# A change to a kernel

A Trainium2 kernel in Tile for eight cores. Each change is traced through the code before it is run; then its result is given, and at the end why.

## The inputs

From the reference program:

~~~python
D_MODEL = 1024
BATCH = 1
SEQ = 256
DEPTH = 2
CHUNK = 64
N_EVEN = (DEPTH + 1) // 2
N_ODD = DEPTH // 2
EPS = 1e-6
ADA_SCALE = 0.5
MIX_WIDTH = D_MODEL
POOL_WIDTH = MIX_WIDTH // 2
POOL_WINDOWS = (2, 4, 8, 16)
N_POOL = len(POOL_WINDOWS)
POOL_GROUP = POOL_WIDTH // N_POOL
S5_WIDTH = MIX_WIDTH - POOL_WIDTH
S5_GROUP = 16
S5_GROUPS = S5_WIDTH // S5_GROUP
S5_STATE = 64
S5_DT_MIN = 1e-3
S5_DT_MAX = 1e-1
M2_INNER = 2 * D_MODEL
M2_HEADDIM = 64
M2_HEADS = M2_INNER // M2_HEADDIM
M2_GROUPS = 8
M2_HPG = M2_HEADS // M2_GROUPS
M2_STATE = 128
M2_CONV = 4
M2_BC = M2_GROUPS * M2_STATE
M2_CONV_DIM = M2_INNER + 2 * M2_BC
M2_PROJ = M2_INNER + M2_CONV_DIM + M2_HEADS
M2_DT_MIN = 1e-3
M2_DT_MAX = 1e-1
FFN_HIDDEN = 2816
N_EXPERTS = 8
TOP_K = 2
EXPERT_HIDDEN = 3584
kernel_name = "hybrid_pool_s5_ssd_moe_streaming_trunk"
~~~

The reference program's inputs, by name, type and shape, before any split over the cores:

~~~text
x: bfloat16 [1, 256, 1024]
c: bfloat16 [1, 1024]
ada_w: bfloat16 [2, 1024, 6144]
ada_b: bfloat16 [2, 6144]
norm_g: bfloat16 [2, 4, 1024]
mix_w_in: bfloat16 [1, 1024, 1024]
pool_w: bfloat16 [1, 4, 128, 128]
pool_scale: bfloat16 [1, 512]
s5_lam_re: bfloat16 [1, 32, 64]
s5_lam_im: bfloat16 [1, 32, 64]
s5_log_step: bfloat16 [1, 32]
s5_b_re: bfloat16 [1, 32, 64, 16]
s5_b_im: bfloat16 [1, 32, 64, 16]
s5_c_re: bfloat16 [1, 32, 16, 64]
s5_c_im: bfloat16 [1, 32, 16, 64]
s5_d: bfloat16 [1, 512]
s5_w_glu: bfloat16 [1, 512, 512]
mix_w_out: bfloat16 [1, 1024, 1024]
ffn_w_gate: bfloat16 [1, 1024, 2816]
ffn_w_up: bfloat16 [1, 1024, 2816]
ffn_w_down: bfloat16 [1, 2816, 1024]
m2_w_in: bfloat16 [1, 1024, 6176]
m2_conv_w: bfloat16 [1, 4, 4096]
m2_conv_b: bfloat16 [1, 4096]
m2_dt_bias: bfloat16 [1, 32]
m2_a_log: bfloat16 [1, 32]
m2_d: bfloat16 [1, 32]
m2_norm_g: bfloat16 [1, 2048]
m2_w_out: bfloat16 [1, 2048, 1024]
moe_w_router: bfloat16 [1, 1024, 8]
moe_b_router: bfloat16 [1, 8]
moe_w_gate: bfloat16 [1, 8, 1024, 3584]
moe_w_up: bfloat16 [1, 8, 1024, 3584]
moe_w_down: bfloat16 [1, 8, 3584, 1024]
~~~

## The kernel

This version passes the check below. Parts that the changes do not touch are left out, as marked.

~~~python
import contextlib
import math
import ml_dtypes
import numpy as np
import concourse.bass as bass
from concourse import mybir
from concourse.kernels.custom_comms.mesh import (
    tile_mesh_allgather_device,
    tile_mesh_alltoall_device,
)
F32 = mybir.dt.float32
BF16 = mybir.dt.bfloat16
I32 = mybir.dt.int32
U32 = mybir.dt.uint32
AF = mybir.ActivationFunctionType
OP = mybir.AluOpType
AX = mybir.AxisListType
PSUM = bass.MemoryType.PSUM
RG = [list(range(8))]
P = 128
T = 256
D = 1024
ND = 8
EPS = 1e-6
CAP = 128
MAGIC = 12582912.0
def input_shard_spec():
    A = ("core_a", "core_b", "hbm")
# ... lines 29 to 68 left out
    cf = np.zeros((4, 4 + 512 + 2 + P), np.float32)
# ... lines 70 to 84 left out
    return ca.astype(bf), cb.astype(bf), cf, band.astype(bf), inv, np.arange(8, dtype=np.float32).reshape(8, 1)
def kernel(tc, ins, outs):
# ... lines 87 to 89 left out
    V, S, G, PE, Q = nc.vector, nc.scalar, nc.gpsimd, nc.tensor, nc.sync
# ... lines 91 to 98 left out
    with (
        tc.tile_pool(name="const", bufs=1) as cp,
        tc.tile_pool(name="slots", bufs=17) as sp,
        tc.tile_pool(name="big", bufs=4) as bp,
        tc.tile_pool(name="psum", bufs=8, space=PSUM) as pp,
        contextlib.ExitStack() as stack,
        contextlib.ExitStack() as stack_m,
    ):
        uid = [0]
        def nm(s):
            uid[0] += 1
            return f"{s}_{uid[0]}"
        def ps(shape, dt=F32):
            n = nm("ps")
            return pp.tile(shape, dt, name=n, tag="ps")
        def slot(shape, dt=BF16):
            n = nm("slot")
            return sp.tile(shape, dt, name=n, tag="slot")
        def big(shape, dt=BF16):
            n = nm("big")
            return bp.tile(shape, dt, name=n, tag="big")
        cur = [None]
        def phase(name):
            stack.close()
            cur[0] = stack.enter_context(tc.tile_pool(name=name, bufs=1))
        def keep(shape, dt, name):
            return cp.tile(shape, dt, name=name, tag=name)
        def cst(shape, dt, name):
            return cur[0].tile(shape, dt, name=name, tag=name)
        def wk(shape, dt, tag, bufs=2):
            return cur[0].tile(shape, dt, name=nm(tag), tag=tag, bufs=bufs)
        def uk(shape, dt, tag, bufs=1):
            return cp.tile(shape, dt, name=nm(tag), tag=tag, bufs=bufs)
# ... lines 132 to 134 left out
        def evac(out, in_):
            evac_i[0] += 1
            if evac_i[0] % 2:
                return V.tensor_copy(out=out, in_=in_)
            act_last[0] = S.copy(out=out, in_=in_)
            return act_last[0]
        def in_order(inst, before):
            tc.add_manual_dep(
                inst.ins,
                before.ins.name,
                mybir.DependencyInfo(mybir.DependencyClass.NoSync, mybir.DependencyReason.DATA),
                reason="engine_order",
            )
        def table(func, before):
            t = S.preload_act_table(func)
            in_order(t, before)
            return t
        todo = []
        def later(nbytes, fn):
            todo.append((nbytes, fn))
        def gated(inst, gate):
            if gate is not None:
                tc.add_manual_dep(
                    inst.ins,
                    gate.ins.name,
                    mybir.DependencyInfo(mybir.DependencyClass.Sync, mybir.DependencyReason.DATA),
                    reason="load_gate",
                )
        def release(gate, budget):
            left = budget * 1e6
            while todo and left > 0:
                n, fn = todo.pop(0)
                left -= n
                gated(fn(), gate)
# ... lines 169 to 173 left out
        S.dma_start(out=ca[:], in_=ca_d[:, :])
        S.dma_start(out=lam[:, 0, :], in_=ins["s5_lam_re"][0].rearrange("(k g) p -> k (g p)", k=2))
        S.dma_start(out=lam[:, 1, :], in_=ins["s5_lam_im"][0].rearrange("(k g) p -> k (g p)", k=2))
# ... lines 177 to 188 left out
        G.dma_start(out=sb[:, 0], in_=ins["s5_b_re"][0].rearrange("(k g) p h -> (g p) k h", k=2))
        G.dma_start(out=sb[:, 1], in_=ins["s5_b_im"][0].rearrange("(k g) p h -> (g p) k h", k=2))
        sc = cst([64, 2, 64], BF16, "sc")
        G.dma_start(out=sc[:, 0], in_=ins["s5_c_re"][0].rearrange("g h p -> (g h) p"))
        G.dma_start(out=sc[:, 1], in_=ins["s5_c_im"][0].rearrange("g h p -> (g h) p"))
# ... lines 194 to 203 left out
        G.dma_start(out=r2[0:1, 0:64], in_=ins["s5_d"][:, :])
        G.dma_start(out=r2[0:1, 64:128], in_=ins["pool_scale"][:, :])
# ... lines 206 to 210 left out
        cf = keep([4, 646], F32, "cf")
# ... lines 212 to 257 left out
        ada_a1, ada_b1 = slot([P, 3072]), slot([P, 3072])
# ... lines 259 to 261 left out
        w_ma = slot([P, ND, 512])
# ... lines 263 to 265 left out
        w_mo = slot([P, 2, D])
        later(5e5, lambda: Q.dma_start(out=w_mo[:], in_=ins["m2_w_out"][0].rearrange("(k p) f -> p k f", p=P)))
        wg_v = ins["moe_w_gate"][0, 0].rearrange("(d p) c -> p d c", p=P)
        wu_v = ins["moe_w_up"][0, 0].rearrange("(d p) c -> p d c", p=P)
        wd_v = ins["moe_w_down"][0, 0].rearrange("(k p) f -> p k f", p=P)
        first_pass = {"g": [], "u": [], "d": []}
        def expert_loads(put, store):
            for q in range(7):
                for key, v in (("g", wg_v), ("u", wu_v)):
                    def go(hf, key=key, v=v, q=q):
                        if hf == 0:
                            store[key].append(slot([P, ND, 512]))
                        return Q.dma_start(out=store[key][q][:, hf * 4 : hf * 4 + 4, :], in_=v[:, hf * 4 : hf * 4 + 4, q * 512 : (q + 1) * 512])
                    put(5e5, lambda go=go: go(0))
                    put(5e5, lambda go=go: go(1))
            for q in range(7):
                def god(hf, q=q):
                    if hf == 0:
                        store["d"].append(slot([P, 4, D]))
                    return Q.dma_start(out=store["d"][q][:, hf * 2 : hf * 2 + 2, :], in_=wd_v[:, q * 4 + hf * 2 : q * 4 + hf * 2 + 2, :])
                put(5e5, lambda god=god: god(0))
                put(5e5, lambda god=god: god(1))
        expert_loads(later, first_pass)
        def rsqrt_steps(x_ap, shape, mul, tag, box):
            v = wk(shape, F32, tag + "_v")
            V.tensor_scalar(out=v[:], in0=x_ap, scalar1=mul, scalar2=EPS, op0=OP.mult, op1=OP.add)
            yield
            yi = wk(shape, I32, tag + "_i")
            V.tensor_scalar(out=yi[:], in0=v[:].bitcast(I32), scalar1=1, scalar2=None, op0=OP.logical_shift_right)
            yield
            y = wk(shape, F32, tag + "_y", bufs=4)
            V.tensor_scalar(out=y[:].bitcast(I32), in0=yi[:], scalar1=-1.0, scalar2=float(0x5F3759DF), op0=OP.mult, op1=OP.add)
            yield
            for _ in range(2):
# ... lines 300 to 302 left out
                t2 = wk(shape, F32, tag + "_t2")
                V.scalar_tensor_tensor(out=t2[:], in0=t[:], scalar=-0.5, in1=v[:], op0=OP.mult, op1=OP.mult)
                yield
                y2 = wk(shape, F32, tag + "_y", bufs=4)
                V.scalar_tensor_tensor(out=y2[:], in0=t2[:], scalar=1.5, in1=y[:], op0=OP.add, op1=OP.mult)
                yield
                y = y2
            box.append(y)
        def warm(n):
            o = ps([P, 512])
            for _ in range(n):
                PE.matmul(o[:, 0:384], lhsT=ident, rhs=ca[:, 0:384], start=True, stop=True)
        def transpose(out, in_, idn):
            PE.transpose(out, in_, idn)
        mod = [keep([P, 48], F32, f"mod{l}") for l in range(2)]
        gain = [keep([P, 4, 8], F32, f"gain{l}") for l in range(2)]
        gates = []
        def mod_mul(blocks):
            mp = ps([P, 512])
            for j, w in enumerate(blocks):
                PE.matmul(mp[:, j : j + 1], lhsT=w, rhs=cT[:], start=True, stop=True)
            return mp
        def mod_send(tag, mp, n):
            mine = keep([P, n], F32, "mm" + tag)
            g = V.tensor_copy(out=mine[:], in_=mp[:, 0:n])
            every = keep([P, 8, n], F32, "me" + tag)
            gates.append(g)
            tile_mesh_allgather_device(tc, every[:], mine[:], "R p f -> S p R f", replica_groups=RG)
            return every
        def blocks_of(t, n):
            return [t[:, j * 128 : (j + 1) * 128] for j in range(n)]
        def mod_recv(every, l, lo, n):
            m = mod[l][:, lo : lo + n]
            V.tensor_reduce(out=m, in_=every[:].rearrange("p r f -> p f r"), op=OP.add, axis=AX.X)
            V.tensor_add(out=m, in0=m, in1=adab[:, l, lo : lo + n])
        def norm_scale(l, i):
            V.scalar_tensor_tensor(out=gain[l][:, 2 * i, :], in0=mod[l][:, 8 + 24 * i : 16 + 24 * i], scalar=1.0, in1=ng[:, l, 2 * i, :], op0=OP.add, op1=OP.mult)
        def branch_gate(l, i):
            V.tensor_mul(out=gain[l][:, 2 * i + 1, :], in0=mod[l][:, 16 + 24 * i : 24 + 24 * i], in1=ng[:, l, 2 * i + 1, :])
        manual = tc.manual_schedule(engines={mybir.EngineType.DVE, mybir.EngineType.Activation, mybir.EngineType.PE, mybir.EngineType.Pool})
        stack_m.enter_context(manual)
        MUL, ADD, SUB = OP.mult, OP.add, OP.subtract
        TWO_PI = 6.283185
        cps = ps([P, 512])
        PE.matmul(cps[:, 0:1], lhsT=c_row[:], rhs=ones[0:1, 0:1], start=True, stop=True)
        lp_ = ps([P, 512], BF16)
        for i in range(2):
            transpose(lp_[:, 2 * i : 2 * i + 2], lam[:, i, :], ident[0:2, 0:2])
        cT = keep([P, 1], BF16, "cT")
        cth = keep([P, 2], F32, "cth")
        S.activation(cth[:, 0:1], cps[:, 0:1], AF.Tanh, scale=0.5)
        V.tensor_scalar(out=cth[:, 1:2], in0=cth[:, 0:1], scalar1=0.5, scalar2=0.5, op0=MUL, op1=ADD)
        V.tensor_mul(out=cT[:], in0=cth[:, 1:2], in1=cps[:, 0:1])
        mpa = mod_mul(blocks_of(ada_a, 16))
        sq = cst([P, 16, 2], F32, "sq")
        stp, lr, li, t0, t1, t2, phi, mag, aph, cs_, sn, den, fr, fi, e0, e1 = (sq[:, i, :] for i in range(16))
        S.activation(stp, lst[:], AF.Exp)
        ss = cst([P, 2], F32, "ss")
        xn = big([P, 2, D])
        S.activation(xn[:, 0, :], x_tok[:, 0, :], AF.Square, accum_out=ss[:, 0:1])
        V.tensor_scalar(out=lr, in0=lp_[:, 0:2], scalar1=-1e-4, scalar2=None, op0=OP.min)
        V.tensor_copy(out=li, in_=lp_[:, 2:4])
        V.scalar_tensor_tensor(out=xn[:, 1, :], in0=x_tok[:, 1, :], scalar=1.0, in1=x_tok[:, 1, :], op0=MUL, op1=MUL, accum_out=ss[:, 1:2])
        mine_a = keep([P, 16], F32, "mma")
        V.tensor_copy(out=mine_a[:], in_=mpa[:, 0:16])
        tabs = slot([P, 3, 512], F32)
        ang, rnd, aab = (tabs[:, i, :] for i in range(3))
        trig = slot([P, 2, 512])
        cosT, sinT = trig[:, 0, :], trig[:, 1, :]
        ev_a = keep([P, 8, 16], F32, "mea")
        tile_mesh_allgather_device(tc, ev_a[:], mine_a[:], "R p f -> S p R f", replica_groups=RG)
        for fn in soon_:
            fn()
        def interleave(*gens):
            live = list(gens)
            while live:
                for g in list(live):
                    try:
                        next(g)
                    except StopIteration:
                        live.remove(g)
        def newton(box):
            yield from rsqrt_steps(ss[:], [P, 2], 1.0 / D, "rs0", box)
# ... lines 386 to 403 left out
        box = []
        interleave(newton(box), phases())
        rs0 = box[0]
        S.activation(mag, t0, AF.Exp)
        S.activation(sn, phi, AF.Sin, scale=TWO_PI)
        S.activation(cs_, aph, AF.Sin, scale=-TWO_PI, bias=epsc[:, 1:2])
        for i in range(2):
            gt = V.tensor_scalar(out=xn[:, i, :], in0=x_tok[:, i, :], scalar1=rs0[:, i : i + 1], scalar2=None, op0=MUL)
            if i == 0:
                release(gt, 3.3)
        pt = ps([P, 512], BF16)
        transpose(pt[:, 0:64], r1[:], ident[0:64, 0:64])
        transpose(pt[:, 64:160], r1b[:], ident[0:96, 0:96])
        transpose(pt[:, 160:164], r2[:], ident[0:4, 0:4])
        par = keep([P, 164], F32, "par")
        V.tensor_copy(out=par[:], in_=pt[:, 0:164])
        ng = par[:, 0:64].rearrange("p (l i d) -> p l i d", l=2, i=4)
        adab = par[:, 64:160].rearrange("p (l c) -> p l c", l=2)
        s5d = par[0:64, 160:161]
        psc = par[64:128, 160:161]
        hpzs = []
        for q in range(2):
            hpz = ps([P, 4, T], BF16)
            for dd in range(4):
                for i in range(2):
                    d = 4 * q + dd
                    transpose(hpz[:, dd, i * 128 : (i + 1) * 128], xn[:, i, d * 128 : (d + 1) * 128], ident)
            hpzs.append(hpz)
        bb = cst([P, 6, 2, 16], F32, "bb")
        bbd = cst([P, 4, 64], BF16, "bbd")
        cbd = cst([64, 2, 2, P], BF16, "cbd")
        def bk(ap):
            return ap.unsqueeze(2).to_broadcast([P, 2, 16])
        def table_steps():
            for k in range(2):
                V.tensor_scalar(out=ang[:, k * T : (k + 1) * T], in0=trow, scalar1=phi[:, k : k + 1], scalar2=None, op0=MUL)
                yield
            V.tensor_scalar(out=rnd, in0=ang, scalar1=MAGIC, scalar2=MAGIC, op0=ADD, op1=SUB)
            yield
            V.tensor_sub(out=ang, in0=ang, in1=rnd)
            S.activation(sinT, ang, AF.Sin, scale=TWO_PI)
            yield
            V.scalar_tensor_tensor(out=aab, in0=ang, scalar=-1.0, in1=ang, op0=MUL, op1=OP.max)
            S.activation(cosT, aab, AF.Sin, scale=-TWO_PI, bias=epsc[:, 1:2])
            yield
        def factor_steps():
# ... lines 450 to 475 left out
            for ri in range(2):
                for k in range(2):
                    V.tensor_tensor(
                        out=bbd[:, 2 * ri + k, :].rearrange("p (g h) -> p g h", g=4),
                        in0=bb[:, 4 + ri, k, :].unsqueeze(1).to_broadcast([P, 4, 16]),
                        in1=bmask[:, k, :].unsqueeze(2).to_broadcast([P, 4, 16]),
                        op=MUL,
                    )
            yield
        h0T = big([P, ND, T])
        def h0_steps():
            mod_recv(ev_a, 0, 0, 16)
            yield
            norm_scale(0, 0)
            yield
            for q in range(2):
                for dd in range(4):
                    d = 4 * q + dd
                    if q:
                        S.activation(h0T[:, d, :], hpzs[q][:, dd, :], AF.Identity, bias=m0[:, d : d + 1], scale=g0[:, 0, d : d + 1])
                    else:
                        V.tensor_scalar(out=h0T[:, d, :], in0=hpzs[q][:, dd, :], scalar1=g0[:, 0, d : d + 1], scalar2=m0[:, d : d + 1], op0=MUL, op1=ADD)
                        yield
        m0, g0 = mod[0], gain[0]
        tb_, fs_, hs_ = table_steps(), factor_steps(), h0_steps()
        for _ in range(2):
# ... lines 502 to 507 left out
        for i in range(2):
            for k in range(2):
                V.tensor_tensor(
                    out=cbd[:, i, k, :].rearrange("c (g p) -> c g p", g=2),
                    in0=sc[:, i, :].unsqueeze(1).to_broadcast([64, 2, 64]),
                    in1=cmask[:, k, :].unsqueeze(2).to_broadcast([64, 2, 64]),
                    op=MUL,
                )
# ... lines 516 to 524 left out
        V.tensor_copy(out=bT[:].rearrange("p a b -> p (a b)"), in_=btp[:])
        u5b = cst([64, T], BF16, "u5b")
        V.tensor_copy(out=u5b[:], in_=up[:, 0:T])
        u5s = cst([64, T], F32, "u5s")
        S.copy(out=u5s[:], in_=up[:, 0:T])
        bu = slot([P, 2, 512])
        for ri in range(2):
            b_ = ps([P, 512])
            for k in range(2):
                PE.matmul(b_[:, k * T : (k + 1) * T], lhsT=bT[:, 2 * ri + k, :], rhs=u5b[:], start=True, stop=True)
            (S.copy if ri else V.tensor_copy)(out=bu[:, ri, :], in_=b_[:])
        utp = ps([P, 512])
        for i in range(2):
            for d in range(ND):
                PE.matmul(utp[:, i * 128 : (i + 1) * 128], lhsT=h0T[:, d, i * 128 : (i + 1) * 128], rhs=w_in[:, d, 64:192], start=d == 0, stop=d == ND - 1)
        ut = cst([P, 2, P], BF16, "ut")
        act_last[0] = S.copy(out=ut[:].rearrange("p i c -> p (i c)"), in_=utp[:, 0:256])
        table(AF.Gelu_apprx_tanh, act_last[0])
        pop = ps([P, 512])
# ... lines 544 to 551 left out
        def scan(z, w):
            for k in range(2):
                V.tensor_tensor_scan(
                    out=z[:, k * T : (k + 1) * T],
                    data0=mag[:, k : k + 1].to_broadcast([P, T]),
                    data1=w[:, k * T : (k + 1) * T],
                    initial=0.0,
                    op0=MUL,
                    op1=ADD,
                )
        V.tensor_mul(out=a0, in0=bur, in1=cosT)
        V.tensor_mul(out=a3, in0=bur, in1=sinT)
        V.tensor_mul(out=a1, in0=bui, in1=sinT)
        V.tensor_mul(out=a2, in0=bui, in1=cosT)
        V.tensor_add(out=wr, in0=a0, in1=a1)
        V.tensor_sub(out=wi_, in0=a2, in1=a3)
        scan(zr, wr)
        ctp = ps([P, 4, 64], BF16)
        for i in range(2):
            for k in range(2):
                transpose(ctp[:, 2 * i + k, :], cbd[:, i, k, :], ident[0:64, 0:64])
        cTm = cst([P, 6, 64], BF16, "cTm")
        S.copy(out=cTm[:, 0:2, :], in_=ctp[:, 0:2, :])
        S.activation(cTm[:, 2:4, :], ctp[:, 0:2, :], AF.Copy, scale=-1.0)
        S.activation(cTm[:, 4:6, :], ctp[:, 2:4, :], AF.Copy, scale=-1.0)
        mpb = mod_mul(blocks_of(ada_b0, 32))
        V.tensor_mul(out=pr[:, 0, :], in0=zr, in1=cosT)
        V.tensor_mul(out=pr[:, 2, :], in0=zr, in1=sinT)
        scan(zi, wi_)
        ev_b = mod_send("b", mpb, 32)
        V.tensor_mul(out=pr[:, 1, :], in0=zi, in1=sinT)
        V.tensor_mul(out=pr[:, 3, :], in0=zi, in1=cosT)
        warm(8)
        yp = ps([P, 512])
        n = 0
        for i, wsel in ((0, 0), (2, 2), (1, 1), (3, 2)):
            for k in range(2):
                PE.matmul(yp[0:64, 0:T], lhsT=cTm[:, 2 * wsel + k, :], rhs=pr[:, i, k * T : (k + 1) * T], start=n == 0, stop=n == 7)
                n += 1
        ypre = cst([64, T], F32, "ypre")
        V.scalar_tensor_tensor(out=ypre[:], in0=u5s[:], scalar=s5d, in1=yp[0:64, 0:T], op0=MUL, op1=ADD)
        yg = cst([64, T], BF16, "yg")
        gt = S.activation(yg[:], ypre[:], AF.Gelu_apprx_tanh)
        release(gt, 1.2)
        yga = cst([64, 8, T], BF16, "yga")
        tile_mesh_allgather_device(tc, yga[:], yg[:], "R p f -> S p R f", replica_groups=RG)
        pooled = cst([P, T], BF16, "pooled")
        V.tensor_mul(out=pooled[:], in0=pop[:, 0:T], in1=invc[:])
        ymix = cst([P, T], BF16, "ymix")
        ypp = ps([P, 512])
        PE.matmul(ypp[64:128, 0:T], lhsT=pool_w[:], rhs=pooled[:], start=True, stop=True)
        S.activation(ymix[64:128, :], ypp[64:128, 0:T], AF.Copy, scale=psc)
        warm(12)
        gl = ps([P, 512])
        for r in range(8):
            PE.matmul(gl[0:64, 0:T], lhsT=w_glu[:, r, :], rhs=yga[:, r, :], start=r == 0, stop=r == 7)
        sg = cst([64, T], F32, "sg")
        S.activation(sg[:], gl[0:64, 0:T], AF.Tanh, scale=0.5)
        V.tensor_scalar(out=sg[:], in0=sg[:], scalar1=0.5, scalar2=0.5, op0=MUL, op1=ADD)
        V.tensor_mul(out=ymix[0:64, :], in0=sg[:], in1=yg[:])
        def down(rs_in, pairs, between=None):
            last = None
            for d0 in range(0, ND, 2):
                o = ps([P, 512])
                for dd in range(2):
                    d = d0 + dd
                    for k, (w, a) in enumerate(pairs):
                        PE.matmul(o[:, dd * T : (dd + 1) * T], lhsT=w[:, d * 128 : (d + 1) * 128], rhs=a, start=k == 0, stop=k == len(pairs) - 1)
                if d0 == 2 and between is not None:
                    between()
                last = evac(
                    rs_in[:, :, d0 * 32 : d0 * 32 + 64].rearrange("p s (d t) -> p d s t", d=2),
                    o[:].rearrange("p (d s t) -> p d s t", d=2, s=8),
                )
            return last
        rs_in = big([P, 8, 256])
        gt = down(rs_in, [(w_out, ymix[:])])
        release(gt, 1.2)
        xT = keep([P, ND, 32], F32, "xT")
        xp = ps([P, 512], BF16)
        for d in range(ND):
            transpose(xp[:, d * 32 : (d + 1) * 32], x_own[:, d * 128 : (d + 1) * 128], ident[0:32, 0:32])
        V.tensor_copy(out=xT[:].rearrange("p d t -> p (d t)"), in_=xp[:, 0:256])
        def flat(ap):
            return ap.rearrange("p d t -> p (d t)")
        def bc_t(ap):
            return ap.unsqueeze(1).to_broadcast([P, ND, 32])
        def bc_d(ap):
            return ap.unsqueeze(2).to_broadcast([P, ND, 32])
        def exchange_reduce(rs_in, extra=False, nwarm=10):
            f = 288 if extra else 256
            rs_out = big([P, 8, f])
            tile_mesh_alltoall_device(tc, rs_out[:], rs_in[:], replica_groups=RG)
            table(AF.Sqrt, act_last[0])
            warm(nwarm)
            acc = ps([P, ND, 32])
            for r in range(8):
                PE.matmul(flat(acc[:]), lhsT=ident, rhs=rs_out[:, r, 0:256], start=r == 0, stop=r == 7)
            return acc, rs_out
        def sumsq(src):
            sqt = uk([P, ND, 32], BF16, "sqt")
            S.activation(sqt[:], src, AF.Square)
            o = ps([P, 512])
            for d in range(ND):
                PE.matmul(o[:, 0:32], lhsT=ones, rhs=sqt[:, d, :], start=d == 0, stop=d == ND - 1)
            return o[:, 0:32]
        def inv_rms(sm, n, tag):
            s = uk([P, 32], F32, tag + "s")
            act_last[0] = S.activation(s[:], sm, AF.Sqrt, scale=1.0 / n, bias=epsc[:, 0:1])
            r = uk([P, 32], F32, tag + "r")
            V.reciprocal(out=r[:], in_=s[:])
            return r
        def add_branch(acc, gain, pre=None):
            sm = sumsq(acc[:])
            ga = uk([P, ND, 32], F32, "ga")
            V.tensor_tensor(out=ga[:], in0=acc[:], in1=bc_d(gain), op=OP.mult)
            if pre is not None:
                sv = uk([P, 32], F32, "sv")
                V.tensor_mul(out=sv[:], in0=sm, in1=pre[:])
                V.tensor_mul(out=sv[:], in0=sv[:], in1=pre[:])
                sm = sv[:]
            r = inv_rms(sm, D, "ra")
            if pre is not None:
                r2_ = uk([P, 32], F32, "r2_")
                V.tensor_mul(out=r2_[:], in0=r[:], in1=pre[:])
                r = r2_
            t = uk([P, ND, 32], F32, "tb")
            V.tensor_tensor(out=t[:], in0=ga[:], in1=bc_t(r[:]), op=OP.mult)
            V.tensor_add(out=flat(xT[:]), in0=flat(xT[:]), in1=flat(t[:]))
        def modulated(gain, shift, budget, func, nwarm=14):
            sm = sumsq(xT[:])
            xg = uk([P, ND, 32], F32, "xg")
            V.tensor_tensor(out=xg[:], in0=xT[:], in1=bc_d(gain), op=OP.mult)
            r = inv_rms(sm, D, "rm")
            table(func, act_last[0])
            t = uk([P, ND, 32], F32, "tc")
            V.tensor_tensor(out=t[:], in0=xg[:], in1=bc_t(r[:]), op=OP.mult)
            h = uk([P, ND, 32], BF16, "hown", bufs=2)
            gt = V.tensor_tensor(out=h[:], in0=t[:], in1=bc_d(shift), op=OP.add)
            release(gt, budget)
            ha = big([P, 8, 256])
            tile_mesh_allgather_device(tc, ha[:], flat(h[:]), "R p f -> S p R f", replica_groups=RG)
            warm(nwarm)
            return ha
        acc, _ = exchange_reduce(rs_in)
        mod_recv(ev_b, 0, 16, 32)
        branch_gate(0, 0)
        norm_scale(0, 1)
        branch_gate(0, 1)
        add_branch(acc, g0[:, 1, :])
        ha = modulated(g0[:, 2, :], m0[:, 24:32], 3.2, AF.Silu, nwarm=0)
        ev_c = mod_send("c", mod_mul(blocks_of(ada_a1, 24) + blocks_of(ada_b1, 24)), 48)
        warm(8)
        hpf = keep([4, 4], F32, "hpf")
        V.tensor_copy(out=hpf[:, 0:3], in_=hp[:])
        S.activation(hpf[:, 3:4], hpf[:, 1:2], AF.Exp)
        drh = keep([4, 2], F32, "drh")
        V.tensor_scalar(out=drh[:], in0=cf[0:4, 516:518], scalar1=hpf[:, 2:3], scalar2=None, op0=OP.mult)
        cvp = ps([P, 4, 8], BF16)
        for b in range(4):
            transpose(cvp[:, b, 0:5], cvr[:, b * 128 : (b + 1) * 128], ident[0:5, 0:5])
        cv = keep([P, 4, 5], F32, "cv")
        V.tensor_copy(out=cv[:], in_=cvp[:, :, 0:5])
        mnp = ps([P, 512], BF16)
        transpose(mnp[:, 0:2], m2n[:], ident[0:2, 0:2])
        m2ng = keep([P, 2], F32, "m2ng")
        V.tensor_copy(out=m2ng[:], in_=mnp[:, 0:2])
        dps = ps([P, 512])
        PE.matmul(dps[:, 0:2], lhsT=cf[0:4, 518:646], rhs=drh[:], start=True, stop=True)
        dcol = keep([P, 2], F32, "dcol")
        V.tensor_copy(out=dcol[:], in_=dps[:, 0:2])
        cdg = slot([P, 16, P])
        for k in range(4):
            for b in range(4):
                V.tensor_scalar(out=cdg[:, 4 * k + b, :], in0=ident, scalar1=cv[:, b, k : k + 1], scalar2=None, op0=OP.mult)
        phase("ph1")
        def hd(ha, d):
            return ha[:, :, d * 32 : (d + 1) * 32]
        act = cst([P, 3, T], BF16, "ffn_act")
        for b, w in ((0, 128), (1, 128), (2, 96)):
            gp, upz = ps([P, 512]), ps([P, 512])
            for o, wt in ((gp, w_fg), (upz, w_fu)):
                for d in range(ND):
                    PE.matmul(o[0:w, 0:T], lhsT=wt[:, d, b * 128 : b * 128 + w], rhs=hd(ha, d), start=d == 0, stop=d == ND - 1)
            gs = wk([P, T], F32, "gs")
            S.activation(gs[0:w, :], gp[0:w, 0:T], AF.Silu)
            V.tensor_mul(out=act[0:w, b, :], in0=gs[0:w, :], in1=upz[0:w, 0:T])
        rs_in = big([P, 8, 256])
        gt = down(rs_in, [(w_fd[:, 0, :], act[:, 0, :]), (w_fd[:, 1, :], act[:, 1, :]), (w_fd[0:96, 2, :], act[0:96, 2, :])])
        release(gt, 1.2)
        mod_recv(ev_c, 1, 0, 48)
        for i in range(2):
            norm_scale(1, i)
            branch_gate(1, i)
        acc, _ = exchange_reduce(rs_in)
        add_branch(acc, g0[:, 3, :])
        m1, g1 = mod[1], gain[1]
        ha = modulated(g1[:, 0, :], m1[:, 0:8], 5.0, AF.Softplus)
        phase("ph2")
        asel = cst([4, 516], F32, "asel")
        V.tensor_scalar(out=asel[:], in0=cf[0:4, 0:516], scalar1=hpf[:, 3:4], scalar2=-1.0, op0=OP.mult, op1=OP.mult)
        xbc = cst([P, 4, 3 + T], BF16, "xbc")
        V.memset(xbc[:, :, 0:3], 0.0)
        def proj(o, wt, lo, n):
            for d in range(ND):
                PE.matmul(o, lhsT=wt[:, d, lo : lo + n], rhs=hd(ha, d), start=d == 0, stop=d == ND - 1)
        onesf = ones_row(cst, V)
        dtp = ps([4, 512])
        proj(dtp[:, 0:T], w_mb, 256, 4)
        dtr = cst([4, 2, T], F32, "dtr")
        dtv, csv = (dtr[:, i, :] for i in range(2))
        table(AF.Exp, S.activation(dtv, dtp[:, 0:T], AF.Softplus, bias=hpf[:, 0:1]))
        V.tensor_tensor_scan(out=csv, data0=onesf[:], data1=dtv, initial=0.0, op0=OP.mult, op1=OP.add)
        bcp = ps([P, 2, T])
        for b in range(2):
            proj(bcp[:, b, :], w_mb, b * 128, 128)
        V.tensor_copy(out=xbc[:, 2:4, 3 : 3 + T], in_=bcp[:])
        tkp = ps([P, 512])
        for i in range(2):
            tsl = slice(i * 128, (i + 1) * 128)
            PE.matmul(tkp[:, 8 + 4 * i : 12 + 4 * i], lhsT=csv[:, tsl], rhs=asel[:, 0:4], start=True, stop=True)
            transpose(tkp[:, 4 * i : 4 * i + 4], dtv[:, tsl], identf[0:4, 0:4])
        tok = cst([P, 2, 2, 4], F32, "tok")
        tokf = tok[:].rearrange("p a b c -> p (a b c)")
        V.tensor_copy(out=tokf, in_=tkp[:, 0:16])
        csb = [ps([P, 512]) for _ in range(2)]
        for j in range(4):
            PE.matmul(csb[j // 2][:, (j % 2) * T : (j % 2 + 1) * T], lhsT=asel[:, 4 + 128 * j : 132 + 128 * j], rhs=csv, start=True, stop=True)
        xsp = ps([P, 2, T])
        for b in range(2):
            proj(xsp[:, b, :], w_ma, 256 + b * 128, 128)
        dec = cst([P, 4, 384], BF16, "dec")
        last = None
        for j in range(4):
            src = csb[j // 2][:, (j % 2) * T : (j % 2 + 1) * T]
            seg = wk([P, 384], F32, "seg")
            V.tensor_scalar(out=seg[:, 0:256], in0=src, scalar1=tok[:, 1, 0, j : j + 1], scalar2=0.0, op0=OP.subtract, op1=OP.min)
            V.tensor_scalar(out=seg[:, 256:384], in0=src[:, 128:256], scalar1=tok[:, 1, 1, j : j + 1], scalar2=0.0, op0=OP.subtract, op1=OP.min)
            last = S.activation(dec[:, j, :], seg[:], AF.Exp)
        V.tensor_copy(out=xbc[:, 0:2, 3 : 3 + T], in_=xsp[:])
        table(AF.Silu, last)
        xc = cst([P, 4, T], BF16, "xc")
# ... lines 794 to 800 left out
        zp = ps([P, 2, T])
        proj(zp[:, 0, :], w_ma, 0, 128)
        cbp = ps([P, 512])
        PE.matmul(cbp[:, 0:256], lhsT=xc[:, 2, 0:128], rhs=xc[:, 3, :], start=True, stop=True)
        PE.matmul(cbp[:, 256:384], lhsT=xc[:, 2, 128:256], rhs=xc[:, 3, 128:256], start=True, stop=True)
        proj(zp[:, 1, :], w_ma, 128, 128)
        cbm = cst([P, 384], BF16, "cbm")
        V.tensor_mul(out=cbm[:, 0:128], in0=cbp[:, 0:128], in1=causal)
        V.tensor_copy(out=cbm[:, 128:256], in_=cbp[:, 128:256])
        V.tensor_mul(out=cbm[:, 256:384], in0=cbp[:, 256:384], in1=causal)
# ... lines 811 to 817 left out
        def mixing(j):
            mm = wk([P, 384], BF16, "mm", bufs=4)
            V.tensor_mul(out=mm[:], in0=dec[:, j, :], in1=cbm[:])
            mms.append(mm)
        xst = cst([P, 2, 4, 64], BF16, "xst")
        for i in range(2):
            mixing(i)
            V.tensor_tensor(
                out=xst[:, i],
                in0=xtp[:, i, :].rearrange("p (j c) -> p j c", j=4),
                in1=tok[:, 0, i, :].unsqueeze(2).to_broadcast([P, 4, 64]),
                op=OP.mult,
            )
        ytp = [ps([P, 512]) for _ in range(2)]
        for j in range(4):
            if j >= 2:
                mixing(j)
            mm = mms[j]
            o = ytp[j // 2][(j % 2) * 64 : (j % 2 + 1) * 64, 0:T]
            PE.matmul(o, lhsT=xst[:, 0, j, :], rhs=mm[:, 0:256], start=True, stop=False)
            PE.matmul(o[:, 128:256], lhsT=xst[:, 1, j, :], rhs=mm[:, 256:384], start=False, stop=True)
        zsg = cst([P, 2, T], F32, "zsg")
        for b in range(2):
            S.activation(zsg[:, b, :], zs[:, b, :], AF.Copy, scale=m2ng[:, b : b + 1])
        gy = cst([P, 2, T], BF16, "gy")
        sq2 = cst([P, 2, T], F32, "sq2")
        ybs = []
        for b in range(2):
            yb = wk([P, T], F32, "yb")
            V.scalar_tensor_tensor(out=yb[:], in0=xc[:, b, :], scalar=dcol[:, b : b + 1], in1=ytp[b][:, 0:T], op0=OP.mult, op1=OP.add)
            V.tensor_mul(out=gy[:, b, :], in0=yb[:], in1=zsg[:, b, :])
            ybs.append(yb)
        for b in range(2):
            V.tensor_mul(out=sq2[:, b, :], in0=ybs[b][:], in1=zs[:, b, :])
        S.activation(sq2[:], sq2[:], AF.Square)
        rs_in = big([P, 8, 288])
        def sq_sum():
            V.tensor_add(out=rs_in[:, :, 256:288], in0=sq2[:, 0, :].rearrange("p (s t) -> p s t", s=8), in1=sq2[:, 1, :].rearrange("p (s t) -> p s t", s=8))
        gt = down(rs_in, [(w_mo[:, 0, :], gy[:, 0, :]), (w_mo[:, 1, :], gy[:, 1, :])], sq_sum)
        release(gt, 1.2)
        acc, rs_out = exchange_reduce(rs_in, extra=True)
        ssp = ps([P, 512])
        for r in range(8):
            PE.matmul(ssp[:, 0:32], lhsT=ones, rhs=rs_out[:, r, 256:288], start=r == 0, stop=r == 7)
        rm = inv_rms(ssp[:, 0:32], 2048, "rq")
        add_branch(acc, g1[:, 1, :], pre=rm)
        ha = modulated(g1[:, 2, :], m1[:, 24:32], 100.0, AF.Silu)
        phase("ph3")
        gu = [ps([P, 4, P]) for _ in range(4)]
        for t in gu:
            V.memset(t[:], 0.0)
        hc = big([P, ND, T])
        for lo, hi, cp_ in ((0, 3, V.tensor_copy), (5, 8, S.copy), (3, 5, V.tensor_copy)):
            cp_(
                out=hc[:, lo:hi, :].rearrange("p d (r t) -> p d r t", r=8),
                in_=ha[:].rearrange("p r (d t) -> p d r t", d=ND)[:, lo:hi],
            )
        def tokens(d, i):
            return hc[:, d, i * 128 : (i + 1) * 128]
# ... lines 877 to 881 left out
        for i in range(2):
            hq = ps([P, D], BF16)
            for d in range(ND):
                transpose(hq[:, d * 128 : (d + 1) * 128], tokens(d, i), ident)
            hqs.append(hq)
        lg = cst([P, 2, 8], F32, "lg")
        V.tensor_tensor(out=lg[:], in0=lp[:], in1=b_r[:].unsqueeze(1).to_broadcast([P, 2, 8]), op=OP.add)
        tv = cst([P, 2, 8], F32, "tv")
        ti = cst([P, 2, 8], U32, "ti")
# ... lines 891 to 893 left out
        V.tensor_copy(out=tf[:], in_=ti[:, :, 0:2])
        mk = cst([P, 2, 2], F32, "mk")
        V.tensor_scalar(out=mk[:], in0=tf[:], scalar1=eid[:, 0:1], scalar2=None, op0=OP.is_equal)
        sel = cst([P, 2], BF16, "sel")
        V.tensor_add(out=sel[:], in0=mk[:, :, 0], in1=mk[:, :, 1])
        self_ = cst([P, 2], F32, "self_")
        V.tensor_add(out=self_[:], in0=mk[:, :, 0], in1=mk[:, :, 1])
        df = cst([P, 2], F32, "df")
        V.tensor_sub(out=df[:], in0=tv[:, :, 0], in1=tv[:, :, 1])
        th = cst([P, 2], F32, "th")
        ht = big([P, 2, D])
        S.copy(out=ht[:, 0, :], in_=hqs[0][:])
        S.activation(th[:], df[:], AF.Tanh, scale=0.5)
        S.copy(out=ht[:, 1, :], in_=hqs[1][:])
        selp = ps([P, 512])
        PE.matmul(selp[:, 0:1], lhsT=ustrict, rhs=sel[:, 0:1], start=True, stop=True)
        PE.matmul(selp[:, 1:2], lhsT=ones, rhs=sel[:, 0:1], start=True, stop=False)
        PE.matmul(selp[:, 1:2], lhsT=ustrict, rhs=sel[:, 1:2], start=False, stop=True)
        PE.matmul(selp[:, 2:3], lhsT=ones, rhs=sel[:, 0:1], start=True, stop=False)
        PE.matmul(selp[:, 2:3], lhsT=ones, rhs=sel[:, 1:2], start=False, stop=True)
        pos = cst([P, 3], F32, "pos")
        V.tensor_copy(out=pos[:], in_=selp[:, 0:3])
# ... lines 916 to 918 left out
        V.tensor_copy(out=cnt[:, 0:1], in_=pos[0:1, 2:3])
        V.tensor_scalar(out=cnt[:, 1:2], in0=pos[0:1, 2:3], scalar1=1.0, scalar2=float(CAP), op0=OP.max, op1=OP.min)
        def gate_steps():
            V.tensor_scalar(out=w2[:, :, 0], in0=th[:], scalar1=0.5, scalar2=0.5, op0=OP.mult, op1=OP.add)
            V.tensor_scalar(out=w2[:, :, 1], in0=th[:], scalar1=-0.5, scalar2=0.5, op0=OP.mult, op1=OP.add)
            V.tensor_mul(out=w2[:], in0=w2[:], in1=mk[:])
            V.tensor_add(out=gate[:], in0=w2[:, :, 0], in1=w2[:, :, 1])
        rs_in = big([P, 8, 256])
        def expert_pass(first, width):
            if first == 0:
                wts = first_pass
            else:
                wts = {"g": [], "u": [], "d": []}
                expert_loads(lambda n, fn: fn(), wts)
            w_g, w_u, w_d = wts["g"], wts["u"], wts["d"]
            pm = cst([P, 2, P], BF16, f"pm{first}")
            pg = cst([P, 2, P], BF16, f"pg{first}")
            po = cst([P, 2], F32, f"po{first}")
            V.tensor_scalar(out=po[:], in0=pos[:, 0:2], scalar1=float(-first), scalar2=None, op0=OP.add)
            for i in range(2):
                V.tensor_scalar(out=pm[:, i, :], in0=iota, scalar1=po[:, i : i + 1], scalar2=self_[:, i : i + 1], op0=OP.is_equal, op1=OP.mult)
            if first == 0:
                gate_steps()
            for i in range(2):
                V.tensor_scalar(out=pg[:, i, :], in0=pm[:, i, :], scalar1=gate[:, i : i + 1], scalar2=None, op0=OP.mult)
            hs = cst([P, ND, P], BF16, f"hs{first}")
            for q in range(2):
                o = ps([P, 4, P])
                for dd in range(4):
                    d = 4 * q + dd
                    for i in range(2):
                        PE.matmul(o[:, dd, :], lhsT=ht[:, i, d * 128 : (d + 1) * 128], rhs=pm[:, i, :], start=i == 0, stop=i == 1)
                evac(hs[:, 4 * q : 4 * q + 4, :], o[:])
            ptp = ps([P, T], BF16)
            for i in range(2):
                transpose(ptp[:, i * 128 : (i + 1) * 128], pg[:, i, :], ident)
            pT = cst([P, T], BF16, f"pT{first}")
            evac(pT[:], ptp[:])
            ac = cst([P, 28, P], BF16, "moe_act")
            for q in range(7):
                gp, up_ = gu[2 * (q % 2)], gu[2 * (q % 2) + 1]
                for o, wt in ((gp, w_g[q]), (up_, w_u[q])):
                    for b in range(4):
                        for d in range(ND):
                            oo, hh = o[:, b, :], hs[:, d, :]
                            if width is not None:
                                oo, hh = oo.shape_from_register(width), hh.shape_from_register(width)
                            PE.matmul(oo, lhsT=wt[:, d, b * 128 : (b + 1) * 128], rhs=hh, start=d == 0, stop=d == ND - 1)
                gs = wk([P, 4, P], F32, "mgs")
                S.activation(gs[:], gp[:], AF.Silu)
                V.tensor_mul(out=ac[:, 4 * q : 4 * q + 4, :], in0=gs[:], in1=up_[:])
            yo = [ps([P, 512]) for _ in range(2)]
            for k in range(28):
                for hf in range(2):
                    PE.matmul(yo[hf][:], lhsT=ac[:, k, :], rhs=w_d[k // 4][:, k % 4, hf * 512 : (hf + 1) * 512], start=k == 0, stop=k == 27)
            ys = cst([P, D], BF16, f"ys{first}")
            for hf in range(2):
                evac(ys[:, hf * 512 : (hf + 1) * 512], yo[hf][:])
            return ys, pT
# ... lines 978 to 980 left out
        width = PE.shape_register(0)
        with tc.manual_schedule(engines={mybir.EngineType.PE}):
            PE.move_shape([width], [((1, n_w),)])
            ys, pT = expert_pass(0, width)
        down(rs_in, [(ys, pT[:])])
        warm(8)
        with tc.If(n_e > CAP):
            ys2, pT2 = expert_pass(CAP, None)
            down(rs_in, [(ys, pT[:]), (ys2, pT2[:])])
        acc, _ = exchange_reduce(rs_in, nwarm=0)
        add_branch(acc, g1[:, 3, :])
        xb = uk([P, ND, 32], BF16, "hown", bufs=2)
        V.tensor_copy(out=flat(xb[:]), in_=flat(xT[:]))
        op_ = ps([P, 256], BF16)
        for d in range(ND):
            q = d // 2
            transpose(op_[32 * q : 32 * q + 32, (d % 2) * 128 : (d % 2 + 1) * 128], xb[:, d, :], ident)
        of = cst([P, 256], BF16, "of")
        V.tensor_copy(out=of[:], in_=op_[:])
        oa = big([P, 8, 256])
        tile_mesh_allgather_device(tc, oa[:], of[:], "R p f -> S p R f", replica_groups=RG)
        ov = outs[0][0].rearrange("(r t) f -> t r f", r=8)
        for q in range(4):
            (Q, S)[q % 2].dma_start(out=ov[:, :, q * 256 : (q + 1) * 256], in_=oa[32 * q : 32 * q + 32, :, :])
def ones_row(cst, V):
    t = cst([4, T], F32, "ones_row")
    V.memset(t[:], 1.0)
    return t
~~~

## The check

Each version is built for the chip and then run in the instruction-level simulator with its race detector on. The run must end, and the outputs must be finite and agree with the reference within bounds. A version can fail by a data race, a semaphore race, a deadlock, NaN or inf, wrong values, a read of memory that it has not written, or a refusal by the build. The simulator fills memory that was never written with NaN and refuses most reads of bytes that still belong to an earlier tile. Tile gives a tile its slot at its first write; tiles of one tag take their slots in the order in which the code first writes them, while other ready work may be reordered; a deadlock over slots is found when the kernel is built.

## Change 1, to the kernel above

~~~diff
--- before.py
+++ after.py
@@ -316,24 +316,22 @@
             PE.transpose(out, in_, idn)
         mod = [keep([P, 48], F32, f"mod{l}") for l in range(2)]
         gain = [keep([P, 4, 8], F32, f"gain{l}") for l in range(2)]
-        gates = []
         def mod_mul(blocks):
             mp = ps([P, 512])
             for j, w in enumerate(blocks):
                 PE.matmul(mp[:, j : j + 1], lhsT=w, rhs=cT[:], start=True, stop=True)
             return mp
-        def mod_send(tag, mp, n):
-            mine = keep([P, n], F32, "mm" + tag)
-            g = V.tensor_copy(out=mine[:], in_=mp[:, 0:n])
-            every = keep([P, 8, n], F32, "me" + tag)
-            gates.append(g)
-            tile_mesh_allgather_device(tc, every[:], mine[:], "R p f -> S p R f", replica_groups=RG)
-            return every
+        def mod_attach(rs_in, mine, n):
+            f = rs_in[:].rearrange("p s f -> p (s f)").bitcast(F32).rearrange("p (s f) -> p s f", s=8)
+            G.tensor_copy(out=f[:, :, 128 : 128 + n], in_=mine.unsqueeze(1).to_broadcast([P, 8, n]))
+        def mod_view(rs_out, n):
+            f = rs_out[:].rearrange("p s f -> p (s f)").bitcast(F32).rearrange("p (s f) -> p s f", s=8)
+            return f[:, :, 128 : 128 + n]
         def blocks_of(t, n):
             return [t[:, j * 128 : (j + 1) * 128] for j in range(n)]
         def mod_recv(every, l, lo, n):
             m = mod[l][:, lo : lo + n]
-            V.tensor_reduce(out=m, in_=every[:].rearrange("p r f -> p f r"), op=OP.add, axis=AX.X)
+            V.tensor_reduce(out=m, in_=every.rearrange("p r f -> p f r"), op=OP.add, axis=AX.X)
             V.tensor_add(out=m, in0=m, in1=adab[:, l, lo : lo + n])
         def norm_scale(l, i):
             V.scalar_tensor_tensor(out=gain[l][:, 2 * i, :], in0=mod[l][:, 8 + 24 * i : 16 + 24 * i], scalar=1.0, in1=ng[:, l, 2 * i, :], op0=OP.add, op1=OP.mult)
@@ -410,7 +408,7 @@
         for i in range(2):
             gt = V.tensor_scalar(out=xn[:, i, :], in0=x_tok[:, i, :], scalar1=rs0[:, i : i + 1], scalar2=None, op0=MUL)
             if i == 0:
-                release(gt, 3.3)
+                release(gt, 5.0)
         pt = ps([P, 512], BF16)
         transpose(pt[:, 0:64], r1[:], ident[0:64, 0:64])
         transpose(pt[:, 64:160], r1b[:], ident[0:96, 0:96])
@@ -484,7 +482,7 @@
             yield
         h0T = big([P, ND, T])
         def h0_steps():
-            mod_recv(ev_a, 0, 0, 16)
+            mod_recv(ev_a[:], 0, 0, 16)
             yield
             norm_scale(0, 0)
             yield
@@ -574,14 +572,16 @@
         S.copy(out=cTm[:, 0:2, :], in_=ctp[:, 0:2, :])
         S.activation(cTm[:, 2:4, :], ctp[:, 0:2, :], AF.Copy, scale=-1.0)
         S.activation(cTm[:, 4:6, :], ctp[:, 2:4, :], AF.Copy, scale=-1.0)
+        rs_in = big([P, 8, 320])
         mpb = mod_mul(blocks_of(ada_b0, 32))
         V.tensor_mul(out=pr[:, 0, :], in0=zr, in1=cosT)
         V.tensor_mul(out=pr[:, 2, :], in0=zr, in1=sinT)
         scan(zi, wi_)
-        ev_b = mod_send("b", mpb, 32)
+        mine_b = keep([P, 32], F32, "mmb")
+        S.copy(out=mine_b[:], in_=mpb[:, 0:32])
         V.tensor_mul(out=pr[:, 1, :], in0=zi, in1=sinT)
         V.tensor_mul(out=pr[:, 3, :], in0=zi, in1=cosT)
-        warm(8)
+        warm(3)
         yp = ps([P, 512])
         n = 0
         for i, wsel in ((0, 0), (2, 2), (1, 1), (3, 2)):
@@ -592,9 +592,10 @@
         V.scalar_tensor_tensor(out=ypre[:], in0=u5s[:], scalar=s5d, in1=yp[0:64, 0:T], op0=MUL, op1=ADD)
         yg = cst([64, T], BF16, "yg")
         gt = S.activation(yg[:], ypre[:], AF.Gelu_apprx_tanh)
-        release(gt, 1.2)
+        release(gt, 2.2)
         yga = cst([64, 8, T], BF16, "yga")
         tile_mesh_allgather_device(tc, yga[:], yg[:], "R p f -> S p R f", replica_groups=RG)
+        mod_attach(rs_in, mine_b[:], 32)
         pooled = cst([P, T], BF16, "pooled")
         V.tensor_mul(out=pooled[:], in0=pop[:, 0:T], in1=invc[:])
         ymix = cst([P, T], BF16, "ymix")
@@ -624,9 +625,8 @@
                     o[:].rearrange("p (d s t) -> p d s t", d=2, s=8),
                 )
             return last
-        rs_in = big([P, 8, 256])
         gt = down(rs_in, [(w_out, ymix[:])])
-        release(gt, 1.2)
+        release(gt, 2.2)
         xT = keep([P, ND, 32], F32, "xT")
         xp = ps([P, 512], BF16)
         for d in range(ND):
@@ -638,12 +638,11 @@
             return ap.unsqueeze(1).to_broadcast([P, ND, 32])
         def bc_d(ap):
             return ap.unsqueeze(2).to_broadcast([P, ND, 32])
-        def exchange_reduce(rs_in, extra=False, nwarm=10):
-            f = 288 if extra else 256
-            rs_out = big([P, 8, f])
+        def exchange_reduce(rs_in, extra=0, waiting=lambda: warm(10)):
+            rs_out = big([P, 8, 256 + extra])
             tile_mesh_alltoall_device(tc, rs_out[:], rs_in[:], replica_groups=RG)
             table(AF.Sqrt, act_last[0])
-            warm(nwarm)
+            waiting()
             acc = ps([P, ND, 32])
             for r in range(8):
                 PE.matmul(flat(acc[:]), lhsT=ident, rhs=rs_out[:, r, 0:256], start=r == 0, stop=r == 7)
@@ -693,15 +692,24 @@
             tile_mesh_allgather_device(tc, ha[:], flat(h[:]), "R p f -> S p R f", replica_groups=RG)
             warm(nwarm)
             return ha
-        acc, _ = exchange_reduce(rs_in)
-        mod_recv(ev_b, 0, 16, 32)
+        mine_c = keep([P, 48], F32, "mmc")
+        def mod_c(i):
+            mp = mod_mul(blocks_of((ada_a1, ada_b1)[i], 24))
+            V.tensor_copy(out=mine_c[:, 24 * i : 24 * i + 24], in_=mp[:, 0:24])
+        def wait_c():
+            mod_c(0)
+            warm(4)
+        acc, rs_out = exchange_reduce(rs_in, extra=64, waiting=wait_c)
+        mod_recv(mod_view(rs_out, 32), 0, 16, 32)
         branch_gate(0, 0)
         norm_scale(0, 1)
         branch_gate(0, 1)
         add_branch(acc, g0[:, 1, :])
         ha = modulated(g0[:, 2, :], m0[:, 24:32], 3.2, AF.Silu, nwarm=0)
-        ev_c = mod_send("c", mod_mul(blocks_of(ada_a1, 24) + blocks_of(ada_b1, 24)), 48)
-        warm(8)
+        mod_c(1)
+        warm(6)
+        rs_in = big([P, 8, 352])
+        mod_attach(rs_in, mine_c[:], 48)
         hpf = keep([4, 4], F32, "hpf")
         V.tensor_copy(out=hpf[:, 0:3], in_=hp[:])
         S.activation(hpf[:, 3:4], hpf[:, 1:2], AF.Exp)
@@ -724,6 +732,14 @@
         for k in range(4):
             for b in range(4):
                 V.tensor_scalar(out=cdg[:, 4 * k + b, :], in0=ident, scalar1=cv[:, b, k : k + 1], scalar2=None, op0=OP.mult)
+        na = keep([4, 1], F32, "na")
+        V.tensor_scalar(out=na[:], in0=hpf[:, 3:4], scalar1=-1.0, scalar2=None, op0=OP.mult)
+        sel3 = keep([68, 516], BF16, "sel3")
+        cs3 = keep([68, T], BF16, "cs3")
+        G.memset(sel3[:], 0.0)
+        G.memset(cs3[:], 0.0)
+        for i in range(3):
+            G.tensor_copy(out=sel3[32 * i : 32 * i + 4, :], in_=cf[0:4, 0:516])
         phase("ph1")
         def hd(ha, d):
             return ha[:, :, d * 32 : (d + 1) * 32]
@@ -736,20 +752,17 @@
             gs = wk([P, T], F32, "gs")
             S.activation(gs[0:w, :], gp[0:w, 0:T], AF.Silu)
             V.tensor_mul(out=act[0:w, b, :], in0=gs[0:w, :], in1=upz[0:w, 0:T])
-        rs_in = big([P, 8, 256])
         gt = down(rs_in, [(w_fd[:, 0, :], act[:, 0, :]), (w_fd[:, 1, :], act[:, 1, :]), (w_fd[0:96, 2, :], act[0:96, 2, :])])
-        release(gt, 1.2)
-        mod_recv(ev_c, 1, 0, 48)
-        for i in range(2):
+        release(gt, 1.6)
+        acc, rs_out = exchange_reduce(rs_in, extra=96)
+        mod_recv(mod_view(rs_out, 48), 1, 0, 48)
+        for i in range(2):
+            branch_gate(1, i)
             norm_scale(1, i)
-            branch_gate(1, i)
-        acc, _ = exchange_reduce(rs_in)
         add_branch(acc, g0[:, 3, :])
         m1, g1 = mod[1], gain[1]
         ha = modulated(g1[:, 0, :], m1[:, 0:8], 5.0, AF.Softplus)
         phase("ph2")
-        asel = cst([4, 516], F32, "asel")
-        V.tensor_scalar(out=asel[:], in0=cf[0:4, 0:516], scalar1=hpf[:, 3:4], scalar2=-1.0, op0=OP.mult, op1=OP.mult)
         xbc = cst([P, 4, 3 + T], BF16, "xbc")
         V.memset(xbc[:, :, 0:3], 0.0)
         def proj(o, wt, lo, n):
@@ -762,24 +775,31 @@
         dtv, csv = (dtr[:, i, :] for i in range(2))
         table(AF.Exp, S.activation(dtv, dtp[:, 0:T], AF.Softplus, bias=hpf[:, 0:1]))
         V.tensor_tensor_scan(out=csv, data0=onesf[:], data1=dtv, initial=0.0, op0=OP.mult, op1=OP.add)
+        V.tensor_scalar(out=cs3[0:4, :], in0=csv, scalar1=na[:, 0:1], scalar2=None, op0=OP.mult)
+        rem = cst([4, T], F32, "rem")
+        V.scalar_tensor_tensor(out=rem[:], in0=csv, scalar=na[:, 0:1], in1=cs3[0:4, :], op0=OP.mult, op1=OP.subtract)
+        mid = cst([4, T], BF16, "mid")
+        V.tensor_copy(out=mid[:], in_=rem[:])
+        S.copy(out=cs3[32:36, :], in_=rem[:])
+        V.tensor_sub(out=cs3[64:68, :], in0=rem[:], in1=mid[:])
         bcp = ps([P, 2, T])
         for b in range(2):
             proj(bcp[:, b, :], w_mb, b * 128, 128)
         V.tensor_copy(out=xbc[:, 2:4, 3 : 3 + T], in_=bcp[:])
+        xsp = ps([P, 2, T])
+        for b in range(2):
+            proj(xsp[:, b, :], w_ma, 256 + b * 128, 128)
         tkp = ps([P, 512])
         for i in range(2):
             tsl = slice(i * 128, (i + 1) * 128)
-            PE.matmul(tkp[:, 8 + 4 * i : 12 + 4 * i], lhsT=csv[:, tsl], rhs=asel[:, 0:4], start=True, stop=True)
+            PE.matmul(tkp[:, 8 + 4 * i : 12 + 4 * i], lhsT=cs3[:, tsl], rhs=sel3[:, 0:4], start=True, stop=True)
             transpose(tkp[:, 4 * i : 4 * i + 4], dtv[:, tsl], identf[0:4, 0:4])
         tok = cst([P, 2, 2, 4], F32, "tok")
         tokf = tok[:].rearrange("p a b c -> p (a b c)")
         V.tensor_copy(out=tokf, in_=tkp[:, 0:16])
         csb = [ps([P, 512]) for _ in range(2)]
         for j in range(4):
-            PE.matmul(csb[j // 2][:, (j % 2) * T : (j % 2 + 1) * T], lhsT=asel[:, 4 + 128 * j : 132 + 128 * j], rhs=csv, start=True, stop=True)
-        xsp = ps([P, 2, T])
-        for b in range(2):
-            proj(xsp[:, b, :], w_ma, 256 + b * 128, 128)
+            PE.matmul(csb[j // 2][:, (j % 2) * T : (j % 2 + 1) * T], lhsT=sel3[:, 4 + 128 * j : 132 + 128 * j], rhs=cs3[:], start=True, stop=True)
         dec = cst([P, 4, 384], BF16, "dec")
         last = None
         for j in range(4):
@@ -828,6 +848,7 @@
                 in1=tok[:, 0, i, :].unsqueeze(2).to_broadcast([P, 4, 64]),
                 op=OP.mult,
             )
+        warm(3)
         ytp = [ps([P, 512]) for _ in range(2)]
         for j in range(4):
             if j >= 2:
@@ -836,6 +857,7 @@
             o = ytp[j // 2][(j % 2) * 64 : (j % 2 + 1) * 64, 0:T]
             PE.matmul(o, lhsT=xst[:, 0, j, :], rhs=mm[:, 0:256], start=True, stop=False)
             PE.matmul(o[:, 128:256], lhsT=xst[:, 1, j, :], rhs=mm[:, 256:384], start=False, stop=True)
+        warm(4)
         zsg = cst([P, 2, T], F32, "zsg")
         for b in range(2):
             S.activation(zsg[:, b, :], zs[:, b, :], AF.Copy, scale=m2ng[:, b : b + 1])
@@ -854,8 +876,8 @@
         def sq_sum():
             V.tensor_add(out=rs_in[:, :, 256:288], in0=sq2[:, 0, :].rearrange("p (s t) -> p s t", s=8), in1=sq2[:, 1, :].rearrange("p (s t) -> p s t", s=8))
         gt = down(rs_in, [(w_mo[:, 0, :], gy[:, 0, :]), (w_mo[:, 1, :], gy[:, 1, :])], sq_sum)
-        release(gt, 1.2)
-        acc, rs_out = exchange_reduce(rs_in, extra=True)
+        release(gt, 1.6)
+        acc, rs_out = exchange_reduce(rs_in, extra=32)
         ssp = ps([P, 512])
         for r in range(8):
             PE.matmul(ssp[:, 0:32], lhsT=ones, rhs=rs_out[:, r, 256:288], start=r == 0, stop=r == 7)
@@ -987,7 +1009,7 @@
         with tc.If(n_e > CAP):
             ys2, pT2 = expert_pass(CAP, None)
             down(rs_in, [(ys, pT[:]), (ys2, pT2[:])])
-        acc, _ = exchange_reduce(rs_in, nwarm=0)
+        acc, _ = exchange_reduce(rs_in, waiting=lambda: None)
         add_branch(acc, g1[:, 3, :])
         xb = uk([P, ND, 32], BF16, "hown", bufs=2)
         V.tensor_copy(out=flat(xb[:]), in_=flat(xT[:]))
~~~

### Trace

1. Inventory, in the diff's order.
 - `mod_send` and `gates` go; `mod_attach` and `mod_view` (fp32 views of `rs_in` and `rs_out`) come; `mod_recv` takes an AP.
 - First release 3.3 to 5.0; `ev_a[:]` passed.
 - `rs_in` [P,8,320], tag `big`, made earlier; `mine_b` by `S.copy`; `warm(3)`.
 - Releases 2.2 and 2.2; `mod_attach` on Pool.
 - `exchange_reduce(extra, waiting)`; `mod_c` in two halves; `mine_c`; second `rs_in` [P,8,352].
 - `na`, `sel3`, `cs3`; `asel` gone; level-1 modulation received after the exchange; release 1.6.
 - cs split into three bf16 terms in `cs3`; `xsp` moved before `tkp`; warms; release 1.6; `extra=32`; `waiting=lambda: None`.

2. View arithmetic. First exchange: 8*320 = 2560 bf16 = 1280 fp32, 160 per s. `f[:, :, 128:160]` is bf16 columns 256 to 319 of each row. `down` writes `d0*32 : d0*32+64`: d0=0 gives 0:64, d0=4 gives 128:192, d0=6 gives 192:256. These are disjoint from the tail, and together all 320 columns are written. Second: 352 bf16 = 176 fp32, and 128:176 is 48 values, all written. `rs_out` is 256+64 = 320 and 256+96 = 352, so the shapes match. Rows start at 640 and 704 bytes and the tails 512 bytes further, all multiples of 4. Closed.

3. Does the exchange deliver what the gather did? `mine.unsqueeze(1).to_broadcast([P, 8, n])` puts the same n values in each destination block. Row r of `rs_out` then holds rank r's values, and `mod_recv` sums over r. That is the old sum. The accumulation reads only `rs_out[:, r, 0:256]`, so fp32 halves never enter the PE as bf16. The bytes cross in a tile declared BF16, with no cast between equal dtypes, so bit patterns should survive.

4. `big` slots, 4 buffers, by first write: x_tok, xn, h0T, rs_in1 (Pool attach), rs_out1, ha1, rs_in2 (attach), rs_out2, ha2. rs_out1 takes x_tok's slot; x_tok was last read when xn was scaled. ha1 takes xn's slot; xn was last read by the `hpzs` transposes, long done. rs_in2 takes h0T's; the `up` and `utp` work ended before the exchange. rs_out2 takes rs_in1's, already sent. ha2 takes rs_out1's, whose reads are the accumulation and `mod_recv`, both earlier. Does a holder wait on a later tile? None does. The early `rs_in = big(...)` takes no slot until its Pool write.

5. Is `mine_b` written first? `S.copy(out=mine_b[:], in_=mpb[:, 0:32])` precedes the Pool read, and Tile adds the wait. The copy lies between the preload of Gelu and its use; the Trainium skill's page "ScalarE: Activation LUTs" says copy sits in every set, so the table survives. Pool reads only SBUF, never `mpb`, as the PSUM rules require.

6. Are the weights loaded at the earlier `mod_c(0)`? `ada_a1` was read after releases 3.3+1.2+1.2+3.2 = 8.9. Now `mod_c(0)` follows 5.0+2.2+2.2 = 9.4, and `mod_c(1)` follows 12.6. Loads pop in one unchanged order, and 9.4 is at least 8.9, so `ada_a1` has been written. At the FFN the total is 12.6 against 8.9; at level 1 it is 12.6+1.6+5.0 = 19.2 against 15.1. No read precedes its load.

7. Do the larger budgets deadlock the 17 `slot` buffers? More expert tiles now come before `cdg` in first-write order. Part of the list before the experts is left out. Estimate: two ada tiles about 1.6, three FFN tiles about 2.1, `w_ma`, `w_mb`, `w_mo` about 2: near 6. At 12.6 that leaves about 7 MB, 7 expert slots. With 3 FFN, 3 SSD and 2 ada tiles this is 15; `cdg` makes 16. At 19.2 about 13 expert tiles stand beside `w_ma`, `w_mb`, `w_mo`, `cdg`: 17, after the FFN tiles are free. Later expert tiles wait on holders that finish without them. At 5.0, before `tabs` and `bu`, hardly any expert tile is out. The exact early count rests on left-out lines; nothing printed shows a cycle.

8. `mine_c` halves: `mod_c(0)` writes 0:24 and `mod_c(1)` 24:48, both before `mod_attach(rs_in, mine_c[:], 48)`. The block order is a1 then b1, as before. Each `mp` is one PSUM tile freed by its DVE copy. `add_branch` uses `g0[:, 1, :]` after `branch_gate(0, 0)`, and its input arrives with `rs_out1`.

9. Level 1: `mod_recv(..., 1, 0, 48)` now follows the exchange; `gain[1]` is first read in the next `modulated`. Swapping `branch_gate` and `norm_scale` touches rows 2i+1 and 2i, independent. Closed.

10. `sel3`: memset of 68 partitions, then copies to 0:4, 32:36 and 64:68 from `cf[0:4, 0:516]`. The Trainium skill's page "GPSIMD Engine Reference" warns that consecutive Pool instructions do not order different cores. Partitions 32 to 35 are written by memset and again by the copy, an overlap that Tile tracks and orders by its semaphores. Input at 0 and output at 32 or 64 are quadrant starts; the Trainium skill does not say that Pool forbids such a shift, so a small doubt remains.

11. `cs3`: Pool memset first, then DVE rows 0:4, ACT rows 32:36, DVE rows 64:68. The old product was csv*(-exp)*cf; now csv*na*cf. hi = bf16(x), rem = x-hi in fp32, mid = bf16(rem), lo = rem-mid: three 8-bit pieces keep about fp32 precision. ACT and DVE round the same fp32 `rem`; `cs3[32:36]` and `mid` agree if both round alike. Rows 4:32 and 36:64 are zero in both operands, so no NaN enters K=68. `cf` rounds exactly if its columns are selectors; `_const_tables` is left out. The two-tensor DVE inputs all start at partition 0, so the quadrant hazard is absent.

12. PSUM in ph2: dtp, bcp, xsp, tkp, csb0, csb1 are six of eight. `xsp` is read after the `dec` loop, which needs only tkp and csb. No cycle. The fp32 transpose shares `tkp` with finished single matmuls, and a start flag clears bits, not data. The extra warms take one short-lived bank each, with no reader.

13. Space: the `big` slot grows 4608 to 5632 bytes, times 4 = 4096; `sel3` and `cs3` add 1544; the gathers `meb` and `mec` give back 2560. Net about 3 KiB in the outer pools; the ph2 pool shrinks slightly. The total cannot be formed.

14. Weighing: no printed access lacks its writer or order. The riskiest new access is the fp32 tail in `rs_in`/`rs_out`, closed by the 128-word offset and equal widths. Remaining doubts are slots, SBUF total and the Pool partition shift. A pass is expected.

Verdict before the run: it passes the check (chance of passing: 80 in 100).

### Result

The version produced NaN or inf.

~~~text
concourse.bass_interp.WorkerFailure: Worker process crashed during simulation: 2 (exit code 1)
Worker 2 raised bass_rust.NonfiniteError: big_42_438 has 20 nan elements, 0.048828125%
~~~

## Trying a fix

The message gives 20 NaNs in a `big` tile, at 0.048828125% of the elements counted: 40960 = 128 * 320, one destination row of the first exchange over all partitions. Unwritten tail columns would hold thousands of NaNs, not 20. `mod_attach` writes 32 fp32 values per row through an fp32 view, but `tile_mesh_alltoall_device(tc, rs_out[:], rs_in[:], ...)` names the same bytes as BF16. The 128 * 32 = 4096 low halves are arbitrary mantissa bits; about one in 256 has all eight exponent bits set, so some 16 NaNs are expected. Step 3 keeps the bits but overlooks that test of values. The transfer needs a type in which all its bytes are finite: fp32 suits the tail, and a pair of bf16 takes its exponent from the finite upper one. Patching `exchange_reduce` also mends the 48-value exchange and adds no collective.

~~~diff
--- before.py
+++ after.py
@@ -322,10 +322,10 @@
                 PE.matmul(mp[:, j : j + 1], lhsT=w, rhs=cT[:], start=True, stop=True)
             return mp
+        def words(t):
+            return t[:].rearrange("p s f -> p (s f)").bitcast(F32).rearrange("p (s f) -> p s f", s=8)
         def mod_attach(rs_in, mine, n):
-            f = rs_in[:].rearrange("p s f -> p (s f)").bitcast(F32).rearrange("p (s f) -> p s f", s=8)
-            G.tensor_copy(out=f[:, :, 128 : 128 + n], in_=mine.unsqueeze(1).to_broadcast([P, 8, n]))
+            G.tensor_copy(out=words(rs_in)[:, :, 128 : 128 + n], in_=mine.unsqueeze(1).to_broadcast([P, 8, n]))
         def mod_view(rs_out, n):
-            f = rs_out[:].rearrange("p s f -> p (s f)").bitcast(F32).rearrange("p (s f) -> p s f", s=8)
-            return f[:, :, 128 : 128 + n]
+            return words(rs_out)[:, :, 128 : 128 + n]
         def blocks_of(t, n):
             return [t[:, j * 128 : (j + 1) * 128] for j in range(n)]
@@ -641,5 +641,5 @@
         def exchange_reduce(rs_in, extra=0, waiting=lambda: warm(10)):
             rs_out = big([P, 8, 256 + extra])
-            tile_mesh_alltoall_device(tc, rs_out[:], rs_in[:], replica_groups=RG)
+            tile_mesh_alltoall_device(tc, words(rs_out), words(rs_in), replica_groups=RG)
             table(AF.Sqrt, act_last[0])
             waiting()
~~~

Both sides of each exchange become fp32 views of 160, 176, 144 or 128 words per row, so the same bytes move and no low half is judged alone. Finite bf16 pairs form finite fp32 words, and the matmuls still read the columns as BF16, where a real NaN would show. No space is added. Remaining risks are whether the collective accepts a bitcast view, and later faults not yet reached, chiefly the Pool copies into `sel3`. A pass is likelier than not. Chance of passing: 77 in 100.

The patched version passed the check.

The pass confirms that an fp32 view of the transfer ends the NaN report, that the collective accepts it, and that the later parts run clean; the patched version was not run on a chip. The same bytes move as before, so the patch quiets the check. It gives up the transfer's test of the lower bf16 of each pair, also in the two exchanges without an fp32 tail. All four calls share `exchange_reduce`, so no other place needs mending.

## Why change 1 failed

The rule that decides comes from the message and the passing run: the simulator tests the elements that a transfer like this one reads in the type of its view. A transfer named as BF16 makes two bf16 numbers of each fp32, and a low half with all exponent bits and any mantissa bit set is a NaN. Before the change these values crossed in `mine` and `every`, both F32, in gathers of their own.

On a chip the copy has equal dtypes and moves bytes, `acc` reads only `rs_out[:, r, 0:256]`, and `mod_view` restores the fp32 words, so only the checker objects.

The trace in hindsight. Step 3 went wrong. It reached the place, "The bytes cross in a tile declared BF16", and ended on "bit patterns should survive". That concerns the bytes, whereas the check also fails on NaN on the way. The step never asked what a low fp32 half is when read as bf16, though it had the `bitcast(F32)` and the BF16 tile in view.

Its remark that fp32 halves never enter the PE as bf16 is true but covers only one reader; the exchange itself reads them too.

Step 14 repeated the error: it named the fp32 tail as the riskiest access and closed it with "the 128-word offset and equal widths", which prove placement and not finiteness. The counts in steps 2, 6 and 13 recompute correctly. Step 10's doubt about the Pool partition shift did not come true in the simulator: the patched version keeps those copies and passed.

To carry over. When a change writes data through a view of one type and a transfer or instruction reads the bytes in another float type, as with fp32 words moved as bf16 here, check each element as a value of the type it is read in against the simulator's NaN test, besides checking offsets and byte preservation.
